# A change to a kernel

A Trainium2 kernel in raw Bass. Each change is traced through the code before it is run; then its result is given, and at the end why.

## The inputs

From the reference program:

~~~python
D_MODEL = 1024
BATCH = 1
SEQ = 256
DEPTH = 2
N_MEM = 256
N_MIXERS = 2
D_MIX = D_MODEL
ML_HEADS = 4
ML_HEAD_DIM = 192
ML_WIDTH = ML_HEADS * ML_HEAD_DIM
ML_CHUNK = 64
RG_WIDTH = 768
RG_BLOCKS = 8
RG_BLOCK_DIM = RG_WIDTH // RG_BLOCKS
RG_CONV = 4
RG_C = 8.0
XA_HEADS = 4
XA_HEAD_DIM = 64
XA_WIDTH = XA_HEADS * XA_HEAD_DIM
PEER_HEADS = 8
PEER_KEYS = 128
PEER_EXPERTS = PEER_KEYS * PEER_KEYS
PEER_HALF = 128
PEER_QDIM = 2 * PEER_HALF
PEER_TOPK = 16
PEER_TOK_BLOCK = 128
DN_ALPHA = (2 * DEPTH) ** 0.25
DN_BETA = (8 * DEPTH) ** -0.25
LN_EPS = 1e-5
N_A = (DEPTH + 1) // 2
N_B = DEPTH // 2
ML_IN = 4 * ML_WIDTH + 2 * ML_HEADS + XA_WIDTH
RG_IN = 2 * RG_WIDTH + XA_WIDTH
N_MIXERS_2 = 4
D_FF = 2816
EPS = 1e-6
S5_GROUP = 16
S5_GROUPS = D_MODEL // S5_GROUP
S5_STATE = 64
DT_MIN = 1e-3
DT_MAX = 1e-1
CONV_W = 31
GM_CHUNK = 128
GM_E = 2 * D_MODEL
GM_HEADS = 8
HEAD_DIM = 64
AT_HEADS = D_MODEL // HEAD_DIM
PATTERNS = ((128, 1), (512, 4), (2048, 16))
BLOCK = 128
def setup_inputs(seed=0):
    out = dict(first_inputs(seed))
    for name, value in second_inputs(seed + 1).items():
        if name != "x":
            out[name + "_2"] = value
    return out
def setup_inputs(seed=0):
    import zlib
    import numpy as np
    out = dict(_drawn_inputs(seed))
    spreads = {}
    factors = {'mlstm_norm_g': 8.0,
     'rglru_conv_b': 5.814,
     'rglru_b_a': 43.955,
     'rglru_b_x': 24.697,
     'peer_w_q': 5.595,
     'peer_subkeys': 5.583,
     'peer_u': 6.181,
     'peer_v': 5.592,
     's5_a_re_2': 200.0,
     's5_b_glu_2': 8.0,
     'cv_b_in_2': 8.0,
     'cv_dw_b_2': 5.117,
     'cv_ln_b_2': 8.0,
     'cv_b_out_2': 6.207,
     's5_a_im_2': 26.712,
     's5_log_dt_2': 28.576,
     's5_b_re_2': 37.168,
     's5_b_im_2': 36.848,
     's5_c_re_2': 37.264,
     's5_c_im_2': 37.32}
    for name, (base, spread) in spreads.items():
        noise = np.random.default_rng([zlib.crc32(name.encode()), seed]).standard_normal(out[name].shape)
        drawn = base * np.exp(spread * noise) if base else spread * noise
        out[name] = __import__('jax').numpy.asarray(drawn.astype(out[name].dtype))
    for name, factor in factors.items():
        out[name] = (out[name] * factor).astype(out[name].dtype)
    return out
~~~

## The kernel

This version passes the check below. Parts that the changes do not touch are left out, as marked.

~~~python
from contextlib import ExitStack
import numpy as np
import concourse.bass as bass
from concourse import mybir
ACT = mybir.ActivationFunctionType
ALU = mybir.AluOpType
AX = mybir.AxisListType.X
F32 = mybir.dt.float32
F32R = mybir.dt.float32r
U32 = mybir.dt.uint32
P = 128
S = 256
TT = S // P
D = 1024
KD = D // P
DEPTH = 2
ALPHA = (2 * DEPTH) ** 0.25
# ... lines 18 to 27 left out
PR_HEADS, PR_K = 8, 16
PR_KEYS = 128
# ... lines 30 to 36 left out
BANKS = 4
HI_SLOTS = 6
U_SLOTS = V_SLOTS = 8
# ... lines 40 to 42 left out
        self.who, self.found, self.n = who, found, 0
    def step(self, label=None):
        self.n += 1
        if label is not None:
            self.found[label] = (self.who, self.n)
        return 1
def weight_plan(A):
    plan = []
    def columns(name, w, c0, n, p=P):
        plan.append((name, w.rearrange("(k p) n -> p k n", p=p)[:, :, c0:c0 + n], p, w.shape[0] // p, n))
    def rows(name, w, r0, k, p=P):
        plan.append((name, w[r0:r0 + k * p, :].rearrange("(k p) n -> p k n", p=p), p, k, w.shape[1]))
    def mix_out(i, p_main, k_main):
        w = A["w_out"][i]
        for c in range(k_main // 2):
            rows(f"wout{i}.{c}", w, 2 * c * p_main, 2, p_main)
        rows(f"wout{i}.x", w, k_main * p_main, 2)
# ... lines 60 to 65 left out
    def ffn(l, s):
# ... lines 67 to 69 left out
        for c in range(FF_T // 2):
            rows(f"w2.{l}{s}.{c}", A["ffn_w2_2"][l, s // 2], 256 * c, 2)
# ... lines 72 to 84 left out
    plan.append(("r.a", A["rglru_w_a"][0].rearrange("g i j -> i g j"), RG_D, RG_B, RG_D))
    plan.append(("r.i", A["rglru_w_x"][0].rearrange("g i j -> i g j"), RG_D, RG_B, RG_D))
# ... lines 87 to 91 left out
    for l in range(DEPTH):
        ffn(l, 0)
        if l == 0:
# ... lines 95 to 98 left out
            for c in range(4):
                rows(f"s.out{c}", A["s5_w_out_2"][0], 256 * c, 2)
        else:
            for c in range(4):
                columns(f"c.a{c}", A["cv_w_in_2"][0], 256 * c, 256)
                columns(f"c.g{c}", A["cv_w_in_2"][0], D + 256 * c, 256)
            for c in range(4):
                rows(f"c.out{c}", A["cv_w_out_2"][0], 256 * c, 2)
        ffn(l, 2)
    return plan
def slots_of(names, slots, start, fixed=()):
    at, last, fills = start, {}, {}
    place = {}
    for name in names:
        if (name[:3] == "w1." or name in ("s.in0", "c.a0")) and at % 2:
            at += 1
        for first, slot in fixed:
            while name == first and at % slots != slot:
# ... lines 117 to 123 left out
def row_plan(A):
    g = [("mnorm", A["mlstm_norm_g"][0])]
    for i in range(DEPTH):
        g += [(f"ln1g{i}", A["ln1_g"][i]), (f"ln1b{i}", A["ln1_b"][i]), (f"ln2g{i}", A["ln2_g"][i]), (f"ln2b{i}", A["ln2_b"][i])]
    for l in range(DEPTH):
# ... lines 129 to 134 left out
COL_PRE, COL_D, COL_GLU, COL_BIN, COL_DWB, COL_LNG, COL_LNB = 0, 48, 56, 64, 80, 88, 96
COL_ROWS = 104
RG_CB, RG_BA, RG_BX, RG_LAM = 32, 40, 48, 56
def build(nc, A, out, known):
    found = {}
# ... lines 140 to 146 left out
    with ctx:
        base = {}
        def sb(name, shape, dt=F32):
            base[name] = -(-nc.sbuf_base // 32) * 32
            return ctx.enter_context(nc.sbuf_tensor(name, shape, dt))
        def over(name, which, at, *shape):
            return nc.alloc_sbuf_tensor_at(name, [P, *shape], F32R, offset=base[which] + 4 * at)
        names = (["pe_steps", "act_steps", "dve_steps", "pool_steps", "params", "tokens", "memory", "stored"]
                 + [f"weights{i}" for i in range(RING)] + [f"rows{i}" for i in range(ROWS)]
                 + [f"u_rows{i}" for i in range(U_SLOTS)] + [f"v_rows{i}" for i in range(V_SLOTS)]
                 + ["s5_b", "s5_c"])
        sems = {n: ctx.enter_context(nc.semaphore(n)) for n in names}
        pe_steps, act_steps, dve_steps, pool_steps, params, tokens, memory, stored, s5_b, s5_c = (
            sems[n] for n in ("pe_steps", "act_steps", "dve_steps", "pool_steps", "params", "tokens", "memory", "stored", "s5_b", "s5_c"))
        def by(label):
            who, n = known[label] if known is not None else ("pe_steps", 1)
            return sems[who], n
        def count_of(label):
            return by(label)[1]
# ... lines 166 to 171 left out
        x_tok = sb("x_tok", [P, TT, D])
        x_fm = sb("x_fm", [P, KD, S])
        mix_fm = sb("mix_fm", [P, RG_B + 2, S])
        rowb = sb("rowb", [P, ROWS, D])
        k_mem = sb("k_mem", [P, DEPTH, 2, S])
        v_mem = sb("v_mem", [P, DEPTH, TT, XA_W])
# ... lines 178 to 182 left out
        skT = sb("skT", [P, 2 * DEPTH, PR_KEYS])
        mask32 = sb("mask32", [P, 32])
        iota16 = sb("iota16", [P, PR_K])
        stat = sb("stat", [P, 64])
        arena = sb("arena", [P, ARENA])
        ps = ctx.enter_context(nc.psum_tensor("ps", [P, BANKS, 512], F32))
# ... lines 189 to 200 left out
        def x_tile(t, k):
            return x_tok[:, t, 128 * k:128 * k + 128]
        block = ctx.enter_context(nc.Block())
        TE = Steps("pe_steps", found)
        AC = Steps("act_steps", found)
        VE = Steps("dve_steps", found)
        PO = Steps("pool_steps", found)
        act, dve, pool, pe = nc.scalar, nc.vector, nc.gpsimd, nc.tensor
        engine_of = {"pe_steps": pe, "act_steps": act, "dve_steps": dve, "pool_steps": pool}
        tiles, tile_bank = [], {}
        def open_tile(name):
            i = len(tiles)
            if i >= BANKS:
                pe.wait_ge(*by("read " + tiles[i - BANKS]))
# ... lines 215 to 220 stand in the diff
        def chunk(name, e=None):
            _, _, p, k, n = chunks[chunk_at[name]]
            slot, fill, _ = ring_at[name]
            if e is not None:
                engine_of[e.who].wait_ge(sems[f"weights{slot}"], 16 * fill)
            return ring[0:p, slot, 0:k * n].rearrange("p (k n) -> p k n", k=k)
        def mm(o, l, r, first, last):
# ... lines 228 to 235 left out
        def act_split(name):
            slot, fill, _ = ring_at[name]
            last = hi_at[name][2]
            if last is not None:
                act.wait_ge(pe_steps, count_of("used " + last))
            act.wait_ge(sems[f"weights{slot}"], 16 * fill)
            act.copy(parts(name)[0], flat(name, ring, slot)).then_inc(act_steps, AC.step("hi " + name))
        def dve_split(name):
            slot, fill, _ = ring_at[name]
            hi, lo = parts(name)
            dve.wait_ge(act_steps, count_of("hi " + name))
            dve.wait_ge(sems[f"weights{slot}"], 16 * fill)
            dve.tensor_tensor(lo, flat(name, ring, slot), hi.bitcast(F32), ALU.subtract).then_inc(dve_steps, VE.step("lo " + name))
# ... lines 249 to 262 left out
        def row(name, e):
            i = rows_at[name]
            engine_of[e.who].wait_ge(sems[f"rows{i % ROWS}"], 16 * (i // ROWS + 1))
# ... lines 266 to 288 left out
        def release(name):
            found[f"used {name}"] = (TE.who, TE.n)
# ... lines 291 to 367 left out
        def act_attention_exps(i, p_of, heads):
            for h in heads:
                act.wait_ge(dve_steps, count_of(f"xmax{i}.{h}"))
                o = tile_of(AC, f"xs{i}.{h}")
                for t in range(TT):
                    act.activation(p_of(h)[:, t, :], o[:, 256 * t:256 * t + 256], ACT.Exp,
                                           bias=stat[:, 2 * h + t:2 * h + t + 1], scale=XA_DH ** -0.5,
# ... lines 375 to 378 left out
                o = tile_of(AC, f"xpT{i}.{h}")
                act.copy(pT_of(h).rearrange("p a b -> p (a b)"), o).then_inc(act_steps, AC.step(f"xpT{i}.{h} ready"))
                found[f"read xpT{i}.{h}"] = (AC.who, AC.n)
        def act_attention_out(i, m0):
            for pair in range(2):
                o = tile_of(AC, f"xo{i}.{pair}")
                act.copy(mix_fm[:, m0 + pair, :], o[:, 0:256]).then_inc(act_steps, AC.step(f"read xo{i}.{pair}"))
            found[f"xa{i} ready"] = (AC.who, AC.n)
# ... lines 387 to 392 stand in the diff
            for h in range(2):
                dve.bn_stats(ln_bn[:, t, h, :], x_tok[:, t, 512 * h:512 * h + 512]).then_inc(dve_steps, VE.step())
        def dve_ln_centred(t, g):
            dve.scalar_tensor_tensor(x_tok[:, t, :], x_tok[:, t, :], ln_ag[:, t, 0:1], row(g, VE), ALU.subtract, ALU.mult).then_inc(
                dve_steps, VE.step(f"row {g}"))
        def dve_ln_scaled(t, b, label):
            dve.scalar_tensor_tensor(x_tok[:, t, :], x_tok[:, t, :], ln_std[:, t:t + 1], row(b, VE), ALU.mult, ALU.add).then_inc(
                dve_steps, VE.step(label))
        def dve_mix_ln(i, t):
            g, b = f"ln1g{i}", f"ln1b{i}"
            dve.wait_ge(pe_steps, count_of(f"acc mix{i}.{t}"))
            dve_ln_sum(t)
# ... lines 405 to 410 left out
            dve.tensor_scalar(ln_std[:, t:t + 1], ln_ag[:, t, 1:2], LN_EPS, None, ALU.add).then_inc(dve_steps, VE.step(f"var mix{i}.{t}"))
            dve_ln_centred(t, g)
            dve.wait_ge(act_steps, count_of(f"std mix{i}.{t}"))
            dve.reciprocal(ln_std[:, t:t + 1], ln_std[:, t:t + 1]).then_inc(dve_steps, VE.step())
            dve.wait_ge(dve_steps, VE.n)
            dve_ln_scaled(t, b, f"x xp{i}.{t}")
            dve.wait_ge(dve_steps, VE.n)
            found[f"row {b}"] = (VE.who, VE.n)
# ... lines 419 to 426 stand in the diff
                dve_ln_stats(t)
                dve.wait_ge(dve_steps, VE.n)
                dve.bn_aggr(ln_ag[:, t, :], ln_bn[:, t, :, :].rearrange("p a b -> p (a b)")).then_inc(dve_steps, VE.step())
                dve.wait_ge(dve_steps, VE.n)
                dve.tensor_scalar(ln_std[:, t:t + 1], ln_ag[:, t, 1:2], LN_EPS, None, ALU.add).then_inc(dve_steps, VE.step(f"var peer{i}.{t}"))
            elif part == 2:
                dve_ln_centred(t, g)
            else:
# ... lines 435 to 441 left out
                found[f"x {('xrt', 'ffn00')[i]}.{t}"] = (VE.who, VE.n)
# ... lines 443 to 446 left out
        def x_transposed(name, e, out_of, scale=None, func=None):
            for c in range(KD // 2):
                who = (AC, VE)[c % 2]
                if who is not e:
                    continue
                o = tile_of(e, f"{name}.{c}")
                if scale is None:
                    dst = out_of[:, 2 * c:2 * c + 2, :].rearrange("p a b -> p (a b)")
                    ins = act.copy(dst, o) if e is AC else dve.tensor_copy(dst, o)
                    ins.then_inc(sems[e.who], e.step(f"read {name}.{c}"))
                else:
                    for k in range(2):
                        dst, sc = out_of[:, 2 * c + k, :], scale[:, 2 * c + k:2 * c + k + 1]
                        if e is AC:
                            ins = act.activation(dst, o[:, 256 * k:256 * k + 256], ACT.Copy, scale=sc)
                        else:
                            ins = dve.tensor_scalar(dst, o[:, 256 * k:256 * k + 256], sc, None, ALU.mult)
                        ins.then_inc(sems[e.who], e.step(f"read {name}.{c}"))
# ... lines 465 to 468 left out
        st_k = area(608, 2 * DEPTH, P)
        st_dt = area(1120, 2)
        st_d = area(1122, 32)
        mem_tok, mem_fm = area(2048, TT, D), area(23952, KD, S)
        def sp_inputs():
            nc.sync.dma_start(mem_tok, A["mem"][0].rearrange("(t p) d -> p t d", p=P)).then_inc(memory, landed("memory", "mem loaded"))
        def sp_weights():
            for i, (name, src, p, k, n) in enumerate(chunks):
                if i == 2:
                    nc.sync.dma_start(x_tok[:, :, :], A["x"][0].rearrange("(t p) d -> p t d", p=P)).then_inc(tokens, landed("tokens", "x loaded"))
                    nc.sync.wait_ge(memory, count_of("mem loaded"))
                slot, _, last = ring_at[name]
                if name in HELD:
                    nc.sync.wait_ge(pe_steps, count_of(f"v used {HELD[name]}"))
                if last is not None:
                    nc.sync.wait_ge(pe_steps, count_of("used " + last))
                nc.sync.dma_start(ring[0:p, slot, 0:k * n].rearrange("p (k n) -> p k n", k=k), src).then_inc(sems[f"weights{slot}"], landed(f"weights{slot}", f"chunk {name}"))
        HELD = {"r.x2": TT * PR_HEADS * PR_K - 10, "w1.00.1": 2 * TT * PR_HEADS * PR_K - 10}
# ... lines 487 to 529 left out
        def dve_setup():
# ... lines 531 to 538 left out
            dve.tensor_copy(iota16[:, :], iota_i[:, 0:PR_K]).then_inc(dve_steps, VE.step())
# ... lines 540 to 675 left out
        def act_mlstm():
# ... lines 677 to 680 left out
            act.activation(g_e[0:4, :], g_e[0:4, :], ACT.Exp, scale=-1.0).then_inc(act_steps, AC.step())
# ... lines 682 to 684 left out
            for c in (1, 3, 5):
# ... lines 686 to 688 left out
                if c == 1:
                    act.wait_ge(dve_steps, count_of("guard sum"))
                    act.activation(g_e[0:4, :], g_e[0:4, :], ACT.Exp, scale=-1.0).then_inc(act_steps, AC.step("gates done"))
# ... lines 692 to 722 left out
        def dve_mlstm():
# ... lines 724 to 755 left out
            def value_chunk(c):
                o = tile_of(VE, f"m.{6 + c}").rearrange("p (t n) -> p t n", t=TT)
                at = 256 * c
                while at < 256 * c + 256:
# ... lines 760 to 823 left out
        u_ring, v_ring = area(0, U_SLOTS, D), area(8192, V_SLOTS, D)
        qT = area(20480, 2, 2, S)
        sc = area(16384, TT, 2 * PR_HEADS * PR_KEYS)
        diag = area(23952, PR_K, P)
        def small(at, slots, *shape):
            n = int(np.prod(shape))
            return [area(at + n * s, *shape) for s in range(slots)]
        sv, si_u, si_f = small(21784, 2, 2, PR_K), small(21848, 2, 2, PR_K), small(21912, 2, 2, PR_K)
        cand, eq = small(21976, 1, PR_K, PR_K)[0], area(22232, 2 * PR_K, PR_K)
        fv, fi = small(22744, 2, PR_K), small(22776, 2, PR_K)
        ab_u, ab_f, ids = area(22808, 2, PR_K), area(22840, 2, PR_K), area(22872, 2, PR_K)
        ix = small(22904, 4, PR_K)
# ... lines 836 to 841 stand in the diff
                    ins = mm(o[:, 256 * (t - ts[0]) + 128 * half:256 * (t - ts[0]) + 128 * half + 128],
                             qT[:, h % 2, half, tokens_of(t)], skT[:, 2 * i + half, :], True, True)
            return ins
        def pe_head_of_tile(i, h, t):
            w = chunk(f"wq{i}.{h}", TE)
            wait_features(f"xp{i}", t)
            o = open_tile(f"pq{i}.{h}.{t}")
            for half in range(2):
# ... lines 850 to 855 left out
        def pe_peer(i):
# ... lines 857 to 871 left out
            for j in range(NJ):
                t = j // PR_HEADS
                if j == PR_HEADS:
                    pe.wait_ge(dve_steps, count_of(f"u used {PR_K * (NJ * i + j) - 1}"))
                for k in range(PR_K):
                    if j == 0 and k == 8:
                        query(2)
                        query_scores(2)
                    if j + 3 < PR_HEADS and k == (4 if j else 10):
                        query(j + 3)
                    if j + 3 < PR_HEADS and k == (10 if j else 14):
                        query_scores(j + 3)
# ... lines 884 to 903 stand in the diff
                act.wait_ge(dve_steps, count_of(f"nmax {i}.{j}"))
                act.activation(ex[b], fv[b], ACT.Exp, bias=nmx[b], accum_out=sm[b]).then_inc(act_steps, AC.step(f"ex {i}.{j}"))
            def read_head_of_tile(h, t):
                o = tile_of(AC, f"pq{i}.{h}.{t}")
                act.copy(qT[:, h, :, tokens_of(t)], o[:, 0:256].rearrange("p (a n) -> p a n", a=2)).then_inc(act_steps, AC.step(f"read pq{i}.{h}.{t}"))
                o = tile_of(AC, f"ps{i}.{h}.{t}")
                act.copy(sc[:, t, 256 * h:256 * h + 256], o[:, 0:256]).then_inc(act_steps, AC.step(f"read ps{i}.{h}.{t}"))
            for t in range(TT):
# ... lines 912 to 918 left out
                act_plain(f"xp{i}", t)
                for h in range(2 - t):
                    read_head_of_tile(h, t)
            def read_head(h):
                o = tile_of(AC, f"pq{i}.{h}")
                act.copy(qT[:, h % 2, :, :].rearrange("p a b -> p (a b)"), o).then_inc(act_steps, AC.step(f"read pq{i}.{h}"))
                o = tile_of(AC, f"ps{i}.{h}")
                act.copy(sc[:, :, 256 * h:256 * h + 256], o.rearrange("p (t n) -> p t n", t=TT)).then_inc(act_steps, AC.step(f"read ps{i}.{h}"))
            for j in range(NJ):
# ... lines 928 to 939 stand in the diff
                if j == 0:
                    read_head(2)
                    numerators(1)
                if j + 3 < PR_HEADS:
                    read_head(j + 3)
                    if j == 1:
                        read_head_of_tile(1, 1)
                    if j + 3 == PR_HEADS - 1:
# ... lines 948 to 953 stand in the diff
            dve.wait_ge(dve_steps, VE.n)
            dve.max_index(out_i[:, a], out_v[:, a], s).then_inc(dve_steps, VE.step())
            dve.wait_ge(dve_steps, VE.n)
            dve.match_replace(s, out_v[:, a], s, NEG).then_inc(dve_steps, VE.step())
            dve.wait_ge(dve_steps, VE.n)
            dve.max(out_v[:, b], s).then_inc(dve_steps, VE.step())
            dve.wait_ge(dve_steps, VE.n)
            dve.max_index(out_i[:, b], out_v[:, b], s).then_inc(dve_steps, VE.step())
            dve.wait_ge(dve_steps, VE.n)
        def dve_select(i, j):
            t, h, b = j // PR_HEADS, j % PR_HEADS, j % 2
# ... lines 965 to 968 left out
            for p in range(2):
                dve_topk(sv[b][:, p, :], si_u[b][:, p, :].bitcast(U32), sc[:, t, 256 * h + 128 * p:256 * h + 128 * p + 128])
            dve.tensor_scalar(si_f[b][:, 0, :], si_u[b][:, 0, :].bitcast(U32), float(PR_KEYS * i), None, ALU.add).then_inc(dve_steps, VE.step())
            dve.tensor_copy(si_f[b][:, 1, :], si_u[b][:, 1, :].bitcast(U32)).then_inc(dve_steps, VE.step())
            dve.tensor_tensor(cand, sv[b][:, 0, :].unsqueeze(2).to_broadcast([P, PR_K, PR_K]),
                                     sv[b][:, 1, :].unsqueeze(1).to_broadcast([P, PR_K, PR_K]), ALU.add).then_inc(dve_steps, VE.step())
# ... lines 975 to 984 left out
            dve.tensor_tensor(eq, ab_f.rearrange("p a b -> p (a b)").unsqueeze(2).to_broadcast([P, 2 * PR_K, PR_K]),
                                     iota16[:, :].unsqueeze(1).to_broadcast([P, 2 * PR_K, PR_K]), ALU.is_equal).then_inc(dve_steps, VE.step())
            dve.wait_ge(dve_steps, VE.n)
            eq4 = eq.rearrange("p (a b) c -> p a b c", a=2)
            dve.tensor_tensor(eq4, eq4, si_f[b].unsqueeze(2).to_broadcast([P, 2, PR_K, PR_K]), ALU.mult).then_inc(dve_steps, VE.step())
# ... lines 990 to 992 left out
            if j >= 4:
                dve.wait_ge(pe_steps, count_of(f"v used {PR_K * (NJ * i + j - 4) + PR_K - 1}"))
            dve.scalar_tensor_tensor(ix[j % 4].bitcast(U32), ids[:, 0, :], float(PR_KEYS), ids[:, 1, :], ALU.mult, ALU.add).then_inc(dve_steps, VE.step(f"ix {i}.{j}"))
# ... lines 996 to 998 left out
        def act_x_row(i, t):
# ... lines 1000 to 1003 left out
            for half in range(2):
                act.copy(x_row(t)[:, 512 * half:512 * half + 512], x_tok[:, t, 512 * half:512 * half + 512]).then_inc(act_steps, AC.step(f"x row {i}.{t}"))
        def dve_dots(i, j, k0, k1):
            t, b = j // PR_HEADS, j % 2
            if k0 == 0 and j >= 2:
                dve.wait_ge(act_steps, count_of(f"gelu {i}.{j - 2}"))
            if k0 == 0 and j % PR_HEADS == 0:
                dve.wait_ge(act_steps, count_of(f"x row {i}.{t}"))
            for k in range(k0, k1):
                g = PR_K * (NJ * i + j) + k
                dve.wait_ge(sems[f"u_rows{g % U_SLOTS}"], 16 * (g // U_SLOTS + 1))
                r = u_ring[:, g % U_SLOTS, :]
                dve.tensor_tensor_reduce(r, r, x_row(t), 1.0, 0.0, ALU.mult, ALU.add, dots[b][:, k:k + 1]).then_inc(dve_steps, VE.step(f"u used {g}"))
            found[f"dots {i}.{j}{coef_part(j, k1 - 1)[1]}"] = (VE.who, VE.n)
        def dve_coef(i, j, k=0):
            b = j % 2
            picks, part = coef_part(j, k)
            if k == 0:
                dve.wait_ge(act_steps, count_of(f"ex {i}.{j}"))
                dve.reciprocal(sm[b], sm[b]).then_inc(dve_steps, VE.step())
                dve.wait_ge(dve_steps, VE.n)
            dve.wait_ge(act_steps, count_of(f"gelu {i}.{j}{part}"))
            if j >= 2:
                dve.wait_ge(act_steps, count_of(f"diag {i}.{j - 2}.{PR_K - 1}"))
# ... lines 1028 to 1033 stand in the diff
            for j in range(NJ):
                if j == NJ - 1:
                    dve_coef(i, j - 1)
                dve_dots(i, j, 0, 2)
                if 0 < j < NJ - 1:
                    dve_coef(i, j - 1, 8 if j == 1 else 0)
                dve_dots(i, j, 2, 4)
                if PR_HEADS + 2 <= j < PR_HEADS + 5:
                    dve_peer_ln(i, 0, (0, 2, 3)[j - PR_HEADS - 2])
                dve_dots(i, j, 4, 8)
                if j in (0, NJ - 1):
                    dve_dots(i, j, 8, 10)
                    dve_coef(i, j)
                if j + 1 < NJ:
# ... lines 1048 to 1059 stand in the diff
        u_table, v_table = (A[n].rearrange("l e d -> (l e) d") for n in ("peer_u", "peer_v"))
        def pool_peer(i):
            def gather(j, k, ring_, sem_, slots, used, table):
                g = PR_K * (NJ * i + j) + k
                if g >= slots:
                    pool.wait_ge(*by(f"{used} used {g - slots}"))
                pool.indirect_dma_start(ring_[:, g % slots, :], None, table,
                                                  bass.IndirectOffsetOnAxis(ix[j % 4][:, k:k + 1].bitcast(U32), 0),
                                                  element_offset=0).then_inc(sems[f"{sem_}{g % slots}"], landed(f"{sem_}{g % slots}", f"{sem_} {g}"))
            def values(j, k):
# ... lines 1070 to 1073 left out
                at = PR_K * (j - 1) + k
                if j < NJ - 1:
                    return [at]
                if j == NJ - 1:
                    first = PR_K * (j - 1)
# ... lines 1079 to 1082 left out
            for j in range(NJ + 1):
                if j < NJ:
                    pool.wait_ge(dve_steps, count_of(f"ix {i}.{j}"))
                for k in range(PR_K):
                    if j < NJ:
                        gather(j, k, u_ring, "u_rows", U_SLOTS, "u", u_table)
                    for v in values(j, k):
                        gather(v // PR_K, v % PR_K, v_ring, "v_rows", V_SLOTS, "v", v_table)
# ... lines 1091 to 1094 left out
        def pe_rglru():
            for c in range(4):
                w = chunk(f"r.x{c}", TE)
                if c == 0:
                    pe_token_halves("xrt", "r.x0", lambda half: w[:, :, half * RG_D:half * RG_D + RG_D], RG_D)
# ... lines 1100 to 1124 left out
        def act_rglru():
            R = slice(0, RG_D)
            act.wait_ge(dve_steps, count_of("abs lam"))
            act.activation(sp_c[R, 1, :], sp_c[R, 1, :], ACT.Exp, scale=-1.0).then_inc(act_steps, AC.step())
# ... lines 1129 to 1136 left out
            for b in range(RG_B):
                act.activation(a_t[R, b, :], r_g[R, b, :], ACT.Exp, scale=sp_c[R, 2, b:b + 1]).then_inc(act_steps, AC.step())
                act.activation(th[R, b, :], r_g[R, b, :], ACT.Tanh, scale=sp_c[R, 3, b:b + 1]).then_inc(act_steps, AC.step())
# ... lines 1140 to 1142 left out
            act.activation(l1[R, :, :], l1[R, :, :], ACT.Exp, scale=-0.5).then_inc(act_steps, AC.step())
            act.wait_ge(act_steps, AC.n)
            act.activation(th[R, :, :], th[R, :, :], ACT.Sqrt, scale=2.0).then_inc(act_steps, AC.step("sqrt parts"))
# ... lines 1146 to 1194 left out
        hn = area(0, TT, D)
# ... lines 1196 to 1206 left out
        def acc_rows(t):
            return acc[:, 2 * t:2 * t + 2, :].rearrange("p a b -> p (a b)")
        def acc_half(t, half):
            return acc[:, 2 * t + half, :]
        def act_post(n, src, t, gain, ready, junk):
# ... lines 1212 to 1220 left out
            act.activation(psq[:, t:t + 1], psq[:, t:t + 1], ACT.Sqrt, scale=1.0 / (D * gain ** 2), bias=eps_of(gain)).then_inc(
                act_steps, AC.step(f"pstd {n}.{t}"))
        def dve_post(n, src, t, tmp, ready, last):
# ... lines 1224 to 1237 left out
            dve.scalar_tensor_tensor(x_tok[:, t, :], tmp[:, t, :], psq[:, t:t + 1], x_tok[:, t, :], ALU.mult, ALU.add).then_inc(
# ... lines 1239 to 1241 left out
        def act_square_mean(n, t, junk):
            act.wait_ge(dve_steps, count_of(f"x {n}.{t}"))
            act.wait_ge(act_steps, AC.n)
            act.activation(junk, x_tok[:, t, :], ACT.Square, accum_out=ssq[:, t:t + 1]).then_inc(act_steps, AC.step())
            act.wait_ge(act_steps, AC.n)
            act.wait_ge(dve_steps, count_of("eps"))
            act.activation(ssq[:, t:t + 1], ssq[:, t:t + 1], ACT.Sqrt, scale=1.0 / D, bias=eps_of(1.0)).then_inc(act_steps, AC.step(f"std {n}.{t}"))
# ... lines 1249 to 1268 left out
        def act_halves(n, t):
            for half in range(2):
                o = tile_of(AC, f"{n}t.{t}.{half}")
                for q in range(4):
                    m = 4 * half + q
                    act.activation(x_hi[:, m, tokens_of(t)], o[:, P * q:P * q + P], ACT.Copy, scale=pre_scale(n)[:, m:m + 1]).then_inc(
                        act_steps, AC.step(f"x hi {n}.{t}.{half}"))
# ... lines 1276 to 1284 left out
        def dve_normed(n, t):
            dve_root(n, t)
            dve.tensor_scalar(hn[:, t, :], x_tok[:, t, :], ssq[:, t:t + 1], None, ALU.mult).then_inc(dve_steps, VE.step(f"hn {n}.{t}"))
        def act_feature_half(n, t):
            o = tile_of(AC, f"{n}t.{t}.0")
            for q in range(4):
                act.activation(x_fm[:, q, tokens_of(t)], o[:, P * q:P * q + P], ACT.Copy, scale=pre_scale(n)[:, q:q + 1]).then_inc(
                    act_steps, AC.step(f"read {n}t.{t}.0"))
        def act_plain(n, t):
            for half in range(2):
                o = tile_of(AC, f"{n}t.{t}.{half}")
                act.copy(x_fm[:, 4 * half:4 * half + 4, tokens_of(t)], o.rearrange("p (k n) -> p k n", k=4)).then_inc(
                    act_steps, AC.step(f"read {n}t.{t}.{half}"))
# ... lines 1298 to 1305 left out
        def act_boundary(n, nxt, src, gain, ready, junk):
            act_post(n, src, 0, gain, ready, junk)
            if nxt[:3] == "ffn":
                names = ffn_chunks(nxt[3], nxt[4])
                act_square_mean(nxt, 0, junk)
                act_halves(nxt, 0)
                act_post(n, src, 1, gain, ready, junk)
                act_split(names[2])
                act_halves(nxt, 1)
                act_split(names[3])
                act_square_mean(nxt, 1, junk)
            elif nxt[:3] == "mid":
                act_square_mean(nxt, 0, junk)
                act_feature_half(nxt, 0)
                act_post(n, src, 1, gain, ready, junk)
                act_square_mean(nxt, 1, junk)
# ... lines 1322 to 1324 left out
        def dve_boundary(n, nxt, src, tmp, ready, first=None):
            for t in range(TT):
# ... lines 1327 to 1329 left out
                if nxt[:3] == "ffn":
                    names = ffn_chunks(nxt[3], nxt[4])
                    if t:
                        dve_split(names[2])
                    dve_halves(nxt, t)
                    if t:
                        dve_split(names[3])
# ... lines 1337 to 1343 left out
        tmp_f = area(0, TT, D)
        junk_f = area(2048, D)
        UNITS = [(c, t) for c in range(FF_T // 2) for t in range(TT)]
        def ffn_chunks(l, s):
            up = [f"{w}.{l}{s}.{c}" for c in range(FF_T // 2) for w in ("w1", "w3")]
            return up + [f"w2.{l}{s}.{c}" for c in range(FF_T // 2)]
        def pe_ffn(l, s, before, nxt, tail):
# ... lines 1351 to 1386 left out
            for c in range(whole):
                down(c, range(TT)).then_inc(pe_steps, TE.step(f"used w2.{l}{s}.{c}"))
# ... lines 1389 to 1394 left out
            for c in range(whole, FF_T // 2):
# ... lines 1396 to 1398 left out
                if c < FF_T // 2 - 1:
                    ins.then_inc(pe_steps, TE.step(f"used w2.{l}{s}.{c}"))
# ... lines 1401 to 1404 left out
        def act_ffn(l, s, nxt, after=()):
            n = f"ffn{l}{s}"
            names = ffn_chunks(l, s)
# ... lines 1408 to 1412 left out
            for i, (c, t) in enumerate(UNITS):
                if i < 2:
                    act_split(names[4 + i])
                elif i > 2:
                    act_split(names[3 + i])
# ... lines 1418 to 1422 left out
                act.activation(sg[:, i % 4, :], o[:, 0:256], ACT.Silu, scale=ssq[:, t:t + 1]).then_inc(act_steps, AC.step(f"silu {n}.{i}"))
# ... lines 1424 to 1427 left out
            for name in names[3 + len(UNITS):] + list(after):
                act_split(name)
            act_boundary(n, nxt, acc_half, 0.5, acc_ready(n), junk_f)
        def dve_ffn(l, s, nxt, after=()):
            n = f"ffn{l}{s}"
            names = ffn_chunks(l, s)
# ... lines 1434 to 1440 left out
            for i, (c, t) in enumerate(UNITS):
                if i < 2:
                    dve_split(names[4 + i])
                elif i > 2:
                    dve_split(names[3 + i])
# ... lines 1446 to 1456 left out
            for name in names[3 + len(UNITS):] + list(after):
                dve_split(name)
            dve_boundary(n, nxt, acc_half, tmp_f, acc_ready(n))
        def pe_out(n, names, lhs, nxt, ready, ready_second=None, lhs_split=None):
            n_all = sum(chunks[chunk_at[c]][3] for c in names)
            for t in range(TT):
# ... lines 1463 to 1465 left out
                for name in names:
# ... lines 1467 to 1480 left out
                    if t and name != names[-1]:
                        ins.then_inc(pe_steps, TE.step(f"used {name}"))
# ... lines 1483 to 1542 left out
        def pe_s5():
# ... lines 1544 to 1595 left out
            pe.wait_ge(dve_steps, count_of("acc ffn00 read"))
# ... lines 1597 to 1614 left out
            for c in range(4):
                if c:
                    glu.append(open_tile(f"s.g{c}"))
# ... lines 1618 to 1624 left out
        def u4_rows(e, c):
            o = tile_of(e, f"s.u{c}")
            for m in range(S5_L):
                for q in range(4):
# ... lines 1629 to 1631 left out
                    ins.then_inc(sems[e.who], e.step(f"read s.u{c}"))
# ... lines 1633 to 1661 left out
        def act_s5_whole(g):
            act.wait_ge(pool_steps, count_of(f"ang {g}"))
            act.activation(whole, ang, ACT.Copy, bias=ROUND).then_inc(act_steps, AC.step())
            act.wait_ge(act_steps, AC.n)
            act.activation(whole, whole, ACT.Copy, bias=-ROUND).then_inc(act_steps, AC.step(f"whole {g}"))
        def act_s5_cs(g):
# ... lines 1668 to 1671 left out
            act.activation(cs[:, b, 1, :, :], ang, ACT.Sin, scale=TWO_PI / 2).then_inc(act_steps, AC.step())
# ... lines 1673 to 1675 left out
            act.activation(cs[:, b, 0, :, :], cs[:, b, 1, :, :], ACT.Copy, scale=-2.0, bias=1.0).then_inc(act_steps, AC.step())
            act.wait_ge(act_steps, AC.n)
            act.activation(cs[:, b, 1, :, :], ang, ACT.Sin, scale=TWO_PI).then_inc(act_steps, AC.step(f"cs {g}"))
        def act_s5():
# ... lines 1680 to 1685 left out
            act.activation(s5v(V_SIN), s5v(V_ANG), ACT.Sin, scale=TWO_PI).then_inc(act_steps, AC.step())
            act.activation(s5v(V_COS), s5v(V_ANG), ACT.Sin, scale=TWO_PI / 2).then_inc(act_steps, AC.step("sines"))
            act_s5_whole(0)
            act_s5_cs(0)
            for part in range(2):
# ... lines 1691 to 1695 left out
                for m in range(0, KD, 4):
                    o = tile_of(AC, f"s.c{part}{m}").rearrange("p (j two h) -> p two j h", two=2, h=16)
                    for two in range(2):
                        r = slice(64 * two, 64 * two + 64)
                        act.activation(cpu[r, 0, part, 4 * m:4 * m + 16, :], o[r, two, :, :], ACT.Copy,
                                       scale=-1.0 if part else 1.0).then_inc(act_steps, AC.step(f"read s.c{part}{m}"))
# ... lines 1702 to 1738 left out
            act_split("s.out0")
            act_split("s.out1")
            for c in range(4):
# ... lines 1742 to 1745 left out
                if c in (1, 2):
                    act_split(f"s.out{c + 1}")
            for name in ffn_chunks(0, 2)[:2]:
                act_split(name)
            act_boundary(n, "ffn02", acc_half, 1.0, acc_ready(n), area(4096, D))
# ... lines 1751 to 1768 left out
        def pool_s5():
            pool.wait_ge(pe_steps, count_of("acc ffn00.1"))
# ... lines 1771 to 1809 left out
        def c_power(eng, E, k, t1, t2):
            states = near_states if E is VE else of_states
            eng.tensor_tensor(t1, cpu[:, 0, :, :, :], states(V_AR[k]), ALU.mult).then_inc(sems[E.who], E.step())
            eng.tensor_tensor(t2, cpu[:, 0, :, :, :], states(V_AI[k]), ALU.mult).then_inc(sems[E.who], E.step())
            eng.wait_ge(sems[E.who], E.n)
            eng.tensor_tensor(cpu[:, k, 0, :, :], t1[:, 0, :, :], t2[:, 1, :, :], ALU.add).then_inc(sems[E.who], E.step())
            eng.tensor_tensor(cpu[:, k, 1, :, :], t1[:, 1, :, :], t2[:, 0, :, :], ALU.subtract).then_inc(sems[E.who], E.step())
            eng.wait_ge(sems[E.who], E.n)
# ... lines 1818 to 1824 left out
        def dve_s5_params():
# ... lines 1826 to 1894 left out
            dve.wait_ge(dve_steps, count_of("acc ffn00 read"))
            dve.tensor_copy(acc[:, 3, 0:288], skT[:, :, :].rearrange("p a b -> p (a b)")[:, 224:512]).then_inc(dve_steps, VE.step())
            dve.wait_ge(dve_steps, VE.n)
        def dve_s5():
# ... lines 1899 to 1945 left out
            dve_split("s.out0")
            dve_split("s.out1")
            dve.wait_ge(pe_steps, count_of(f"s.y {S5_G - 1}"))
            for c in range(4):
# ... lines 1950 to 1955 left out
                if c in (1, 2):
                    dve_split(f"s.out{c + 1}")
            for name in ffn_chunks(0, 2)[:2]:
                dve_split(name)
            dve_boundary(n, "ffn02", acc_half, tmp_s5, acc_ready(n))
        tmp_s5 = area(11264, TT, D)
# ... lines 1962 to 1968 left out
        tmp_c = area(9600, TT, D)
# ... lines 1970 to 1981 left out
        def pe_conv():
            n = "mid11"
            for c in range(4):
# ... lines 1985 to 1987 left out
                for f in range(2):
                    if c == 0 and f == 0:
                        continue
# ... lines 1991 to 1999 left out
            for k in range(CV_TAPS):
                pe.wait_ge(act_steps, count_of(f"tap {k}"))
                mm(acc[:, 0, 0:S], c_diag[:, k % 15, :], z_pad[:, PE_TAP, k:k + S], k == 0, k == CV_TAPS - 1).then_inc(
                    pe_steps, TE.step(f"tap used {k}"))
# ... lines 2004 to 2022 left out
        def act_products(n_f, f, k0, k1):
            act.wait_ge(dve_steps, count_of(f"read c.{f}"))
            for k in range(k0, k1):
                i = CV_TAPS * n_f + k
                if i >= 8:
                    act.wait_ge(pool_steps, count_of(f"product used {i - 8}"))
                act.activation(c_prod[:, i % 8, :], z_pad[:, f, k:k + S], ACT.Copy, scale=tap_of(f, k)).then_inc(act_steps, AC.step(f"product {i}"))
        def pool_conv():
            for n_f, (f, taps_here) in enumerate(POOL_WORK):
                at = CV_TAPS * n_f
                for k in range(2):
                    to = c_odd_pool if k else c_acc[:, f, :]
                    pool.wait_ge(act_steps, count_of(f"product {at + k}"))
                    if k == 0:
                        pool.tensor_scalar(to, c_prod[:, (at + k) % 8, :], col[:, COL_DWB + f:COL_DWB + f + 1], None, ALU.add).then_inc(
                            pool_steps, PO.step(f"product used {at + k}"))
                    else:
                        pool.tensor_copy(to, c_prod[:, (at + k) % 8, :]).then_inc(pool_steps, PO.step(f"product used {at + k}"))
                for k in range(2, taps_here):
# ... lines 2042 to 2044 left out
                    pool.tensor_tensor(to, to, c_prod[:, (at + k) % 8, :], ALU.add).then_inc(pool_steps, PO.step(f"product used {at + k}"))
# ... lines 2046 to 2049 left out
        def act_conv():
            n = "mid11"
            act.wait_ge(pe_steps, count_of("acc ffn10.1"))
            for k in range(15):
                act.activation(c_diag[:, k, :], ident[:, :], ACT.Copy, scale=tap_of(PE_TAP, k)).then_inc(act_steps, AC.step(f"tap {k}"))
# ... lines 2055 to 2063 left out
            for k in range(15, CV_TAPS):
                act_products(len(POOL_TAPS), SHARED, min(k - 15, POOL_SHARE), min(k - 14, POOL_SHARE))
                act.wait_ge(pe_steps, count_of(f"tap used {k - 15}"))
                act.activation(c_diag[:, k % 15, :], ident[:, :], ACT.Copy, scale=tap_of(PE_TAP, k)).then_inc(act_steps, AC.step(f"tap {k}"))
            act_products(len(POOL_TAPS), SHARED, CV_TAPS - 15, POOL_SHARE)
            act.wait_ge(pe_steps, count_of(f"tap used {CV_TAPS - 1}"))
# ... lines 2070 to 2081 left out
            for t in range(TT):
                for k in range(KD):
                    act.wait_ge(dve_steps, count_of(f"normed c{t}.{k // 4}"))
                    act.activation(c_tile(t)[:, k, :], c_tile(t)[:, k, :], ACT.Silu, bias=col[:, COL_LNB + k:COL_LNB + k + 1],
                                   scale=col[:, COL_LNG + k:COL_LNG + k + 1]).then_inc(act_steps, AC.step(f"c silu {t}.{k}"))
            for name in ffn_chunks(1, 2)[:2]:
                act_split(name)
            act_boundary(n, "ffn12", out_half, 1.0, lambda t: f"c out {t}", c_sq[:, 0:4, :].rearrange("p a b -> p (a b)"))
        def dve_conv():
            n = "mid11"
            dve.memset(z_pad[:, :, 0:CP], 0.0).then_inc(dve_steps, VE.step())
            dve.memset(ones_d, 1.0 / D).then_inc(dve_steps, VE.step())
# ... lines 2094 to 2156 left out
            for name in ffn_chunks(1, 2)[:2]:
                dve_split(name)
            def out_rows(t):
                dve.wait_ge(pe_steps, count_of(f"acc {n}.{t}"))
                dve.tensor_tensor(tmp_c[:, t, :], acc_rows(t), row("cvbout", VE), ALU.add).then_inc(dve_steps, VE.step(f"c out {t}"))
                dve.wait_ge(dve_steps, VE.n)
                found["row cvbout"] = (VE.who, VE.n)
            dve_boundary(n, "ffn12", out_half, area(0, TT, D), lambda t: f"c out {t}", out_rows)
        def out_half(t, half):
            return tmp_c[:, t, 512 * half:512 * half + 512]
        def pool_rows(a, b):
            plan = row_plan(A)
            for i in range(a, b):
# ... lines 2170 to 2173 left out
                pool.dma_start(rowb[:, i % ROWS, 0:w], src.partition_broadcast(P)).then_inc(sems[f"rows{i % ROWS}"], landed(f"rows{i % ROWS}", f"row loaded {name}"))
        @block.tensor
        def _(_):
# ... lines 2177 to 2184 left out
            for i in range(DEPTH):
# ... lines 2186 to 2195 left out
        def _(_):
            act_param_loads()
            x_transposed("mem", AC, mem_fm)
            act_memory_keys(0)
            act_memory_values(0)
            x_transposed("x0", AC, x_fm)
            for i in range(DEPTH):
                if i == 0:
                    act_mlstm()
                else:
                    act_plain("xrt", 1)
# ... lines 2207 to 2219 stand in the diff
                act_split(name)
            act_halves("ffn00", 1)
            act_square_mean("ffn00", 1, junk_f)
            act_ffn(0, 0, "mid01")
            act_s5()
            act_ffn(0, 2, "ffn10", ffn_chunks(1, 0)[:2])
            act_ffn(1, 0, "mid11")
            act_conv()
            act_ffn(1, 2, "end")
        @block.vector
        def _(_):
# ... lines 2231 to 2233 left out
            for i in range(DEPTH):
# ... lines 2235 to 2239 left out
            dve_halves("ffn00", 1)
            for name in ffn_chunks(0, 0)[2:4]:
                dve_split(name)
            dve_root("ffn00", 1)
            dve_ffn(0, 0, "mid01")
            dve_s5()
            dve_ffn(0, 2, "ffn10", ffn_chunks(1, 0)[:2])
# ... lines 2247 to 2264 left out
        def _(sync):
            sp_inputs()
            sp_weights()
            for t in range(TT):
                sync.wait_ge(dve_steps, count_of(f"x end.{t}"))
                sync.dma_start(out[0, P * t:P * t + P, :], x_tok[:, t, :]).then_inc(stored, landed("stored", "stored"))
# ... lines 2271 to 2278 left out
def kernel(**inputs):
    import concourse.bacc as bacc
    from concourse.bass_utils import run_bass_kernel_spmd
    def program(known):
        nc = bacc.Bacc("TRN2", target_bir_lowering=False, num_devices=1)
        A = {n: nc.dram_tensor(f"in_{n}", inputs[n].shape, F32, kind="ExternalInput").ap() for n in _INS}
        out = nc.dram_tensor("out", (1, S, D), F32, kind="ExternalOutput").ap()
# ... lines 2286 to 2291 left out
~~~

## The check

Each version is built for the chip and then run in the instruction-level simulator with its race detector on. The run must end, and the outputs must be finite and agree with the reference within bounds. A version can fail by a data race, a semaphore race, a deadlock, NaN or inf, wrong values, a read of memory that it has not written, or a refusal by the build. The simulator fills memory that was never written with NaN and refuses most reads of bytes that still belong to an earlier tile. The race detector takes semaphore waits and drains, with what follows from them, as order. Queue order serves between TensorE's matmuls and transposes, except in the row-tile case below; on another engine it does not order a compute instruction's write after an earlier compute instruction's read, whatever the distance. It also counts as data races, when nothing orders them, two engines on one PSUM bank and 32-partition quadrant, reads included; two matmuls from different row tiles of one tiling mode into one bank and quadrant; and two Pool instructions in which different Q7 cores both read or both write the same 16 partitions, the cores being counted from each operand's start partition. A wait on an engine's compute instruction covers its earlier compute instructions. Most reads of SBUF or PSUM bytes last written under another tensor's name are refused, padding included.

## Change 1, to the kernel above

~~~diff
--- before.py
+++ after.py
@@ -215,6 +215,11 @@
             tiles.append(name)
             tile_bank[name] = i % BANKS
             return ps[:, i % BANKS, :]
+        def past_token_rows(i):
+            while len(tiles) % BANKS != 2:
+                name = f"token rows {i}.{len(tiles) % BANKS}"
+                tile_bank[name] = len(tiles) % BANKS
+                tiles.append(name)
         def tile_of(e, name):
             engine_of[e.who].wait_ge(pe_steps, count_of("tile " + name))
             return ps[:, tile_bank[name], :]
@@ -387,6 +392,8 @@
         x_hi, x_lo = over("x_hi", "x_fm", 0, KD, S), over("x_lo", "mix_fm", 0, KD, S)
         ln_bn, ln_ag, ln_std = (stat[:, 0:24].rearrange("p (t a b) -> p t a b", t=2, a=2),
                                 stat[:, 24:28].rearrange("p (t b) -> p t b", t=2), stat[:, 28:30])
+        def dve_ln_joined(t):
+            dve.tensor_tensor(x_tok[:, t, :], x_tok[:, t, :], acc_rows(t), ALU.add).then_inc(dve_steps, VE.step())
         def dve_ln_sum(t):
             dve.scalar_tensor_tensor(x_tok[:, t, :], x_tok[:, t, :], ALPHA, acc_rows(t), ALU.mult, ALU.add).then_inc(dve_steps, VE.step())
         def dve_ln_stats(t):
@@ -419,8 +426,11 @@
         def dve_peer_ln(i, t, part):
             g, b = f"ln2g{i}", f"ln2b{i}"
             if part == 0:
-                dve.wait_ge(pe_steps, count_of(f"v used {PR_K * (NJ * i + PR_HEADS * (t + 1)) - 1}"))
-                dve_ln_sum(t)
+                dve.wait_ge(pe_steps, count_of(f"v summed {i}.{t}"))
+                if t:
+                    dve_ln_joined(t)
+                else:
+                    dve_ln_sum(t)
                 dve.wait_ge(dve_steps, VE.n)
                 found[f"acc peer{i} read"] = (VE.who, VE.n)
             elif part == 1:
@@ -836,6 +846,9 @@
         ex, dots, gel, coef = small(22968, 2, PR_K), small(23000, 2, PR_K), small(23032, 2, PR_K), small(23064, 2, PR_K)
         nmx, sm = small(23096, 2, 1), small(23098, 2, 1)
         NJ = TT * PR_HEADS
+        DVE_FROM = 12
+        def on_dve(j, k):
+            return j == NJ - 1 and k >= DVE_FROM
         def scores(i, o, h, ts):
             for t in ts:
                 for half in range(2):
@@ -884,20 +897,33 @@
                     if j == 1 and k == 12:
                         pe_head_of_tile(i, 1, 1)
                         release(f"wq{i}.1")
-                    if j == NJ - 1 and k == 10:
+                    if j == NJ - 1 and k == 0:
+                        past_token_rows(i)
                         pe_tokens(("xrt", "ffn00")[i], 0)
+                    if on_dve(j, k):
+                        continue
                     g = PR_K * (NJ * i + j) + k
                     pe.wait_ge(act_steps, count_of(f"diag {i}.{j}.{k}"))
                     pe.wait_ge(sems[f"v_rows{g % V_SLOTS}"], 16 * (g // V_SLOTS + 1))
                     for half in range(2):
                         ins = mm(acc[:, 2 * t + half, :], diag[:, k, :], v_ring[:, g % V_SLOTS, 512 * half:512 * half + 512],
-                                 j % PR_HEADS == 0 and k == 0, j % PR_HEADS == PR_HEADS - 1 and k == PR_K - 1)
+                                 j % PR_HEADS == 0 and k == 0, (j, k) in ((PR_HEADS - 1, PR_K - 1), (NJ - 1, DVE_FROM - 1)))
                     ins.then_inc(pe_steps, TE.step(f"v used {g}"))
+                    found[f"v summed {i}.{t}"] = (TE.who, TE.n)
             found[f"acc peer{i}"] = (TE.who, TE.n)
         def coef_part(j, k):
             if 0 < j < NJ - 1:
                 return slice(0, PR_K), ""
             return (slice(0, 8), " first") if k < 8 else (slice(8, PR_K), "")
+        def act_first_tile(i):
+            if i == 0:
+                act_plain("xrt", 0)
+            else:
+                act_halves("ffn00", 0)
+                act.wait_ge(dve_steps, count_of(f"ix {i}.{NJ - 1}"))
+                for name in ffn_chunks(0, 0)[:2]:
+                    act_split(name)
+                act_square_mean("ffn00", 0, sc[:, 0, 0:D])
         def act_peer(i):
             def numerators(j):
                 b = j % 2
@@ -928,12 +954,16 @@
                 b = j % 2
                 for k in range(PR_K):
                     picks, part = coef_part(j, k)
+                    if j == NJ - 1 and k == 8:
+                        act_first_tile(i)
                     if k == picks.start:
                         act.wait_ge(dve_steps, count_of(f"dots {i}.{j}{part}"))
                         act.activation(gel[b][:, picks], dots[b][:, picks], ACT.Gelu).then_inc(act_steps, AC.step(f"gelu {i}.{j}{part}"))
                         act.wait_ge(dve_steps, count_of(f"coef {i}.{j}{part}"))
                         if j == PR_HEADS + 2:
                             act_sqrt(f"peer{i}.0", ln_std[:, 0:1])
+                    if on_dve(j, k):
+                        continue
                     if j:
                         act.wait_ge(pe_steps, count_of(f"v used {PR_K * (NJ * i + j - 1) + k}"))
                     act.activation(diag[:, k, :], ident[:, :], ACT.Copy, scale=coef[b][:, k:k + 1]).then_inc(act_steps, AC.step(f"diag {i}.{j}.{k}"))
@@ -948,6 +978,8 @@
                         act_x_row(i, 1)
                 if j + 2 < NJ:
                     numerators(j + 2)
+                if j == NJ - 4:
+                    act.activation(x_tok[:, 1, :], x_tok[:, 1, :], ACT.Copy, scale=ALPHA).then_inc(act_steps, AC.step(f"x scaled {i}"))
         def dve_topk(out_v, out_i, s):
             a, b = slice(0, 8), slice(8, 16)
             dve.max(out_v[:, a], s).then_inc(dve_steps, VE.step())
@@ -1028,6 +1060,15 @@
             dve.scalar_tensor_tensor(coef[b][:, picks], ex[b][:, picks], sm[b], gel[b][:, picks], ALU.mult, ALU.mult).then_inc(
                 dve_steps, VE.step(f"coef {i}.{j}{part}"))
             dve.wait_ge(dve_steps, VE.n)
+        def dve_value_rows(i):
+            j = NJ - 1
+            dve.wait_ge(act_steps, count_of(f"x scaled {i}"))
+            for k in range(DVE_FROM, PR_K):
+                g = PR_K * (NJ * i + j) + k
+                dve.wait_ge(sems[f"v_rows{g % V_SLOTS}"], 16 * (g // V_SLOTS + 1))
+                dve.scalar_tensor_tensor(x_tok[:, 1, :], v_ring[:, g % V_SLOTS, :], coef[j % 2][:, k:k + 1], x_tok[:, 1, :],
+                                         ALU.mult, ALU.add).then_inc(dve_steps, VE.step(f"v used {g}"))
+                dve.wait_ge(dve_steps, VE.n)
         def dve_peer(i):
             dve_select(i, 0)
             dve_mix_ln(i, 1)
@@ -1048,12 +1089,21 @@
                     dve_select(i, j + 1)
                 if j == PR_HEADS + 2:
                     dve_peer_ln(i, 0, 1)
-                dve_dots(i, j, 10 if j in (0, NJ - 1) else 8, PR_K)
-            dve_coef(i, NJ - 1, 8)
+                dve_dots(i, j, 10 if j in (0, NJ - 1) else 8, 12 if j == NJ - 1 else PR_K)
             if i == DEPTH - 1:
                 dve_halves("ffn00", 0)
-                for name in ffn_chunks(0, 0)[:2]:
-                    dve_split(name)
+            dve_dots(i, NJ - 1, 12, 13)
+            if i == DEPTH - 1:
+                dve_split(ffn_chunks(0, 0)[0])
+            dve_dots(i, NJ - 1, 13, 14)
+            if i == DEPTH - 1:
+                dve_split(ffn_chunks(0, 0)[1])
+            dve_dots(i, NJ - 1, 14, PR_K)
+            for bank in range(BANKS):
+                found[f"read token rows {i}.{bank}"] = (VE.who, VE.n)
+            dve_coef(i, NJ - 1, 8)
+            dve_value_rows(i)
+            if i == DEPTH - 1:
                 dve_root("ffn00", 0)
             for part in range(4):
                 dve_peer_ln(i, 1, part)
@@ -2207,13 +2257,6 @@
                     act_rglru()
                 act_sqrt(f"mix{i}.0", ln_std[:, 0:1])
                 act_peer(i)
-                if i == 0:
-                    act_plain("xrt", 0)
-                else:
-                    act_square_mean("ffn00", 0, junk_f)
-                    act_halves("ffn00", 0)
-                    for name in ffn_chunks(0, 0)[:2]:
-                        act_split(name)
                 act_sqrt(f"peer{i}.1", ln_std[:, 1:2])
             act.wait_ge(pe_steps, count_of("acc peer1"))
             for name in ffn_chunks(0, 0)[2:4]:
~~~

### Trace

1. The hunks in order.
   - `past_token_rows` appends placeholder names to `tiles` until the length is 2 modulo 4.
   - `dve_ln_joined` adds `acc_rows(t)` to `x_tok[:, t, :]`.
   - `dve_peer_ln` part 0 waits on "v summed", and joins for t=1.
   - `DVE_FROM = 12` and `on_dve` single out j=15, k=12..15.
   - `pe_peer` moves `pe_tokens` from k=10 to k=0, skips those four rows and moves the last flag.
   - `act_first_tile` moves ACT work to j=15, k=8, with junk in `sc`; ACT skips diag 12..15.
   - ACT scales `x_tok[:, 1, :]` by ALPHA at j=12.
   - `dve_value_rows` adds four rows into `x_tok`.
   - `dve_peer` splits the last dots around `dve_halves` and two splits.
   - The old ACT block after `act_peer` goes.

2. Ring of PSUM tiles. `open_tile` waits on the read label of `tiles[i - BANKS]`.
   - At length 0 mod 4, placeholders take banks 0 and 1. The token tiles open on 2 and 3, still waiting on real earlier tiles. At length 2 there are none; at length 1, only bank 1.
   - At length 3 the placeholder in bank 3 would make the second token tile wait for "read token rows i.3", a DVE count after `dve_dots(i, NJ - 1, 14, PR_K)`. In layer 1 the preceding `dve_halves` needs that token tile, so a cycle would follow.
   - Peer tiles come in pairs: a token transpose has two halves, and every query opens pq and ps. Peer parity is therefore that of the mixer before it. The mixer's openings are partly left out (lines 291 to 367 and 540 onward), so the residue cannot be formed. The printed attention names count ten (four xs, four xpT, two xo), which is even. Nothing printed shows residue 3.

3. Does a placeholder lose a wait on the real tile below it? The next tile in bank 0 waits only for "read token rows", a DVE step after dot 15.15. The old tiles in that bank are peer query tiles, read by ACT no later than about j=4. DVE has since waited on gelu counts from ACT j=13, which cover those reads. The labels are set for all four banks, so no lookup is missing. This closes by transitivity.

4. Labels that changed engine. "v used g" for k=12..15 of j=15 is now a DVE step. The printed consumers are as follows.
   - ACT waits pe_steps for j-1, at most 14: PE.
   - `dve_select` uses j-4, at most 11: PE.
   - HELD uses 246 and 502, both (15, 6): PE.
   - Pool uses `*by(...)`, which returns the semaphore with the count. For layer 1, g=256..259 waits on 248..251 (PE) and g=260..263 on 252..255 (dve_steps).

   Each wait names the right semaphore.

5. Accumulation. For t=1 the first flag is at (8, 0) and the last at (15, 11). "v summed i.0" ends at (7, 15) and "v summed i.1" at (15, 11), and DVE waits for that PE step before reading `acc`. PE touches no t=1 bank after it until "acc peer read". No bank conflict arises.

6. `x_tok[:, 1, :]`. ACT copies it into x_row around j=4, then rewrites it in place at j=12. Queue order alone would not order that write after the read. However, DVE waits for "x row i.1" at j=8, and ACT has since waited for dots 8 to 12, which come after it. PE's read for the xp transposes is covered by ACT's tile wait in `act_plain`. DVE waits "x scaled" before its first row.

   The arithmetic is ALPHA·x + Σ(k=12..15) coef·v, then + acc, which equals the old `dve_ln_sum` value. Each update is followed by `dve.wait_ge(dve_steps, VE.n)`. The operands are SBUF fp32 with a [P,1] scalar, a form already used in `dve_ln_scaled`.

7. v rows on DVE. g=252..255 sit in slots 4..7, and each waits for its v_rows count, 16·(g // 8 + 1) = 512. coef[1][:, 12..15] comes from `dve_coef(i, 15, 8)`, which ends with a wait. Could ACT in layer 1 refill slots 4..7 through `act_split(name)` after "acc peer1", which now precedes the DVE reads? `act_sqrt(f"peer{i}.1", ...)` stands first on that queue. Its body is unseen, but its input, "var peer1.1", is made after the value rows. An ACT wait for that step covers them.

8. Deadlock around j=15.
   - DVE runs dots 0..9, `dve_coef` for the first half, then dots 10 and 11, then `dve_halves` in layer 1. It needs ACT's "x hi", issued at k=8.
   - ACT reaches k=8 after diag 0..7, which need coef first and "v used" of j=14. PE opens the token tiles after j=14 and before (15, 0), without needing diag 15.
   - Pool's u gathers 15.12..15 need "u used" 15.4..7, already given before the halves.
   - ACT's splits need ix 1.15 (DVE at j=14) and weights for w1.00.0 and w3.00.0. Only w1.00.1, later in the list, is held, to (15, 6).
   - DVE's `dve_split` waits then follow ACT steps that do not need the remaining dots; ACT waits for dots second only after `act_first_tile`.

   No cycle appears, given step 2.

9. The earlier ACT work. `act_plain("xrt", 0)` overwrites x_fm columns of t=0; its readers, the queries, ended by j=4, and ACT has waited for later PE counts. In layer 1, x_hi covers x_fm the same way, and x_lo covers mix_fm, whose output matmuls preceded the peer phase.

   `act_square_mean` now writes junk to `sc[:, 0, 0:D]`, arena 16384..17408. u_ring is still live, so the old `junk_f` at 2048 would have collided; `sc` does not overlap it. The last user of `sc` is `dve_select(1, 15)`, covered by the ix 1.15 wait.

   Does that junk overlap the hi slots of the first two chunks, which DVE's split reads? The address formula of `parts` is left out, so this cannot be decided. Likewise the homes of ssq and eps are unseen.

10. Skipped diag 12..15. ACT also skips the waits on "v used" 14.12..15. Layer 1, j=0 rewrites those diag slots without a wait, but by then ACT has waited for "var peer0.1", which follows "v summed 0.1" at (15, 11). PE increments cover earlier matmuls, so the j=14 reads are done. Closed.

11. Weighing. No certain fault stands on the printed lines. The conditional ones are residue 3 in step 2 (a hang) and overlap of `sc` with hi slots in step 9 (a race); neither is shown. The riskiest new access is DVE's accumulation into `x_tok[:, 1, :]`, closed by `dve.wait_ge(act_steps, count_of(f"x scaled {i}"))` and the wait after each row. The forecast is a pass.

Verdict before the run: it passes the check (chance of passing: 73 in 100).

### Result

The version passed the check. It also gave the right result on a Trainium2 chip.

## Why change 1 passed

A near version deadlocked:

~~~text
DeadlockException: Deadlock detected!
simulate(): machine quiescent with 10 timeline(s) still parked — deadlock:
  Core 0: DVE waits for ACT, ACT waits for DVE.
  Core 0: DVE is stuck at I-15339 (TensorScalarPtr, kernel.py:1334): act_steps (Sem101) is 754 and must be >= 759. ACT I-10187 (Activation, kernel.py:961) would add 1, but ACT is stuck at it; 837 more instructions would add to it.
  Core 0: ACT is stuck at I-10187 (Activation, kernel.py:961): dve_steps (Sem102) is 1666 and must be >= 1680. DVE I-15339 (TensorScalarPtr, kernel.py:1334) would add 1, but DVE is stuck at it; 863 more instructions would add to it.
[cut]
~~~

From that version to this one:

~~~diff
--- before.py
+++ after.py
@@ -963,6 +963,4 @@
                         if j == PR_HEADS + 2:
                             act_sqrt(f"peer{i}.0", ln_std[:, 0:1])
-                    if j == NJ - 1 and k == 8:
-                        act_first_tile(i)
                     if on_dve(j, k):
                         continue
~~~

The riskiest place is the order on ACT at j = NJ - 1, k = 8. DVE runs `dve_halves("ffn00", 0)` before dots 12 to 15, while ACT's second gelu waits for all of those dots. The version holds because `act_first_tile(i)` is called once, above `act.wait_ge(dve_steps, count_of(f"dots {i}.{j}{part}"))`, so ACT issues "x hi" before it blocks.

The near version kept that call and made another after the gelu and coef waits. `Steps.step` does `self.found[label] = (self.who, self.n)`, so a label issued twice keeps its later count. DVE's wait for "x hi" therefore named the second call.

The message agrees. ACT is stuck at the gelu `Activation`, with act_steps at 754. The gelu would make 755 and the second call's four half-0 copies 759, which is DVE's target. ACT's target is 14 steps beyond 1666. Six printed ones remain (four dots, two splits), so the other eight are likely those of `dve_halves`, whose body is left out. DVE's instruction is thus likely its first, in layer 1.

The rule comes from the code: a wait takes the last count recorded under its label, and each queue issues in order.

The trace in hindsight. The forecast was right. Step 8 decided it: "ACT waits for dots second only after `act_first_tile`" is exactly the order that the near version broke. It did not mention that a repeated label takes the later count, which is how the near version failed.



Steps 2, 7, 9 and 10 rested on left-out lines: the tile residue before the peer phase, the body of `act_sqrt`, and the address formula of `parts`. Step 5's claim about PE after (15, 11) also runs past what is printed. The pass settles, for the simulator, that no residue-3 hang and no reported race with `sc` or the hi slots arises. The separate chip run gave the right result.

To carry over. When a labelled block is moved on one engine, check that it is issued only once and stands above any wait whose producer needs that label, because a repeated label records the later count.
